# A change to a kernel

A Trainium2 kernel in raw Bass. Each change is traced through the code before it is run; then its result is given, and at the end why.

## The inputs

From the reference program:

~~~python
D_MODEL = 1024
BATCH = 1
SEQ = 512
DEPTH = 2
GRID_W = 64
CTX_LEN = 256
N_EVEN = (DEPTH + 1) // 2
N_ODD = DEPTH // 2
RNN_WIDTH = D_MODEL // 2
LRU_HEADS = 8
LRU_HEAD_DIM = RNN_WIDTH // LRU_HEADS
LRU_CONV = 4
LRU_C = 8.0
LRU_A_MIN = 0.9
LRU_A_MAX = 0.999
HYENA_WIDTH = D_MODEL // 2
HYENA_ORDER = 2
HYENA_SHORT_CONV = 3
FILTER_EMB = 33
FILTER_HIDDEN = 64
HYENA_DECAY_TARGET = 1e-2
HYENA_FAST_PCT = 0.3
HYENA_SLOW_PCT = 1.5
HYENA_SHIFT = 0.05
IN_WIDTH = 2 * RNN_WIDTH + (HYENA_ORDER + 1) * HYENA_WIDTH
CONF_KERNEL = 31
N_EXPERTS = 16
EC_CAPACITY = 2
EXPERT_FF = 1024
N_MOD = 6
EPS = 1e-6
DEPTH_2 = 1
N_MIXERS = 4
MIX_WIDTH = 256
HEAD_DIM = 64
N_HEADS = 4
NORM_EPS = 1e-6
NEG_INF = -1e30
GDN_CONV = 4
GDN_CHUNK = 64
SG_CHUNK = 128
SG_GROUPS = 4
SG_GROUP_DIM = MIX_WIDTH // SG_GROUPS
RWKV_DECAY_RANK = 64
RWKV_A_RANK = 64
RWKV_GN_EPS = 64e-5
RW_WIDTH = 3 * MIX_WIDTH + RWKV_DECAY_RANK + RWKV_A_RANK
NSA_KV_DIM = HEAD_DIM
NSA_CMP_LEN = 32
NSA_SEL_BLOCK = 64
def setup_inputs(seed=0):
    out = dict(first_inputs(seed))
    for name, value in second_inputs(seed + 1).items():
        if name != "x":
            out[name + "_2"] = value
    return out
def setup_inputs(seed=0):
    import zlib
    import numpy as np
    out = dict(_drawn_inputs(seed))
    spreads = {}
    factors = {'conv_a_b': 2.772,
     'lru_br': 51.932,
     'lru_bi': 27.395,
     'conv_b_b': 6.671,
     'filt_freq': 2.904,
     'cf_b1': 8.0,
     'cf_dw_b': 7.293,
     'cf_ln_b': 8.0,
     'cf_b2': 8.0,
     'sg_ln_gain_2': 4.685,
     'sg_ln_bias_2': 32.819,
     'sg_b_s_2': 3.004,
     'rw_w_up_2': 3.293,
     'rw_a0_2': 5.545,
     'rw_k_k_2': 136.26,
     'rw_k_a_2': 3.283,
     'rw_gn_bias_2': 8.0,
     'nsa_cmp_pos_2': 4.99,
     'gdn_norm_2': 2.736,
     'rw_gn_gain_2': 2.978}
    for name, (base, spread) in spreads.items():
        noise = np.random.default_rng([zlib.crc32(name.encode()), seed]).standard_normal(out[name].shape)
        drawn = base * np.exp(spread * noise) if base else spread * noise
        out[name] = jnp.asarray(drawn.astype(out[name].dtype))
    for name, factor in factors.items():
        out[name] = (out[name] * factor).astype(out[name].dtype)
    return out
~~~

## The kernel

This version passes the check below. Parts that the changes do not touch are left out, as marked.

~~~python
import math
import numpy as np
import concourse.bass as bass
from concourse import mybir
F32 = mybir.dt.float32
ALU = mybir.AluOpType
ACT = mybir.ActivationFunctionType
AXX = mybir.AxisListType.X
P = 128
T = 512
D = 1024
KD = D // P
NT = T // P
TC = 256
NE = 16
NPAIR = NE // 2
CAP = 2 * T // NE
# ... lines 18 to 50 left out
CONST = [("ident", 128), ("ones", 128), ("sign", 128), ("signs", 1), ("blk1", 128), ("i64", 64), ("strict", 64), ("incl", 64),
         ("level", LEVELS * 64), ("reset", 512), ("sela", 256), ("selb", 256),
         ("iota", 128), ("dist", 512), ("distw", 384), ("cdist", 4 * 32), ("cseen", 4),
# ... lines 54 to 60 left out
def shape_constants():
# ... lines 62 to 80 left out
    put("iota", np.tile(np.arange(P)[None, :] % 64 + 1, (P, 1)))
    m = np.arange(512)[None, :]
    d = p + 384 - m
    put("dist", np.where(d >= 0, d, BIG))
# ... lines 85 to 132 left out
class Kernel:
# ... lines 134 to 153 left out
        self.bank = [nc.alloc_psum_tensor(f"bank{i}", [P, 512], F32) for i in range(8)]
# ... lines 155 to 167 left out
    def at(self, name):
        sem, value = self.known[name] if self.known else ("vector", 1)
        return self.sem(sem), value
    def vec(self, ins, name=None):
        ins.then_inc(*self.up("vector", name))
        self.nc.vector.wait_ge(self.sems["vector"], self.count["vector"])
    def act(self, ins, name=None):
        ins.then_inc(*self.up("scalar", name))
        self.nc.scalar.wait_ge(self.sems["scalar"], self.count["scalar"])
    def mm(self, out, lhsT, rhs, start=True, stop=True):
        return self.nc.tensor.matmul(out, lhsT, rhs, start=start, stop=stop, skip_group_check=True)
    def turn(self, out, in_, n=P):
        return self.nc.tensor.transpose(out, in_, self.con("ident", 0, n, 0, n))
# ... lines 181 to 186 left out
    def con(self, name, i=0, n=None, p0=0, p1=P):
        o = COFF[name] + i
        return self.C[p0:p1, o:o + (n if n is not None else dict(CONST)[name] - i)]
# ... lines 190 to 219 left out
def strips_tensor(k, name, c, kd, src, b):
    t = k.nc.tensor
    t.wait_ge(*k.at(f"{name}.sq{c}"))
    for g in range(4):
        ins = k.mm(k.bank[b][32 * g:32 * g + 32, 0:P], k.con("ones", 0, 32), src[:, g * P:(g + 1) * P], c == 0, c == kd - 1)
    ins.then_inc(*k.up("tensor", f"{name}.sum{c}"))
def square_scalar(k, name, c, dst, src, ready, scale=1.0):
    k.nc.scalar.wait_ge(*k.at(ready))
    k.act(k.nc.scalar.activation(dst, src, ACT.Square, scale=scale), f"{name}.sq{c}")
def root_table_scalar(k):
    k.act(k.nc.scalar.activation(k.SM[:, 63:64], k.con("ones", 0, 1), ACT.Sqrt))
# ... lines 231 to 237 left out
def apart_vector(k, name, i=0, rows=None, strip="strip"):
    rows = k.RT[:, i, :] if rows is None else rows
    k.vec(k.nc.vector.tensor_tensor(fm3(k.RS[i][:, :], 4), rows.unsqueeze(1).broadcast_to([P, 4, P]),
                                    k.con(strip).unsqueeze(2).broadcast_to([P, 4, P]), ALU.mult), f"{name}.strips")
# ... lines 242 to 245 left out
def spread_tensor(k, name, b, i=0):
    t = k.nc.tensor
    t.wait_ge(*k.at(f"{name}.strips"))
    k.mm(k.bank[b][:, :], k.con("ones"), k.RS[i][:, :]).then_inc(*k.up("tensor", f"{name}.spread"))
# ... lines 250 to 253 left out
        k.vec(v.scalar_tensor_tensor(out=dst(c), in0=src(c), scalar=k.GA[:, slot, c:c + 1], in1=k.bank[b][:, :],
                                     op0=ALU.mult, op1=ALU.mult), f"{name}.scaled{c}")
# ... lines 256 to 266 left out
def rms_tensor(k, name, kd, n, b=7):
    for c in range(kd):
        k.nc.tensor.wait_ge(*k.at(f"{name}.sq{c}"))
        k.mm(k.bank[b][:, 0:n], k.con("ones"), k.SQ[:, c % 2, 0:n], c == 0, c == kd - 1).then_inc(
# ... lines 271 to 286 left out
        k.act(k.nc.scalar.activation(dst(c), dst(c), ACT.Identity, bias=shift(c)), f"{name}.shifted{c}")
# ... lines 288 to 293 left out
def project_steps(k, name, sources, free=(None, None)):
    p = k.nc.sync
    for i, src in enumerate(sources):
# ... lines 297 to 335 left out
    def product(dst, w, y, start=True):
# ... lines 337 to 387 left out
def pair_vector(k, f, name, i, gate, last):
# ... lines 389 to 391 left out
    def add(x, y, e, done=None):
        g = gate(2 * i + e)
# ... lines 394 to 418 left out
def dwconv_vector(k, dst, src, n, wname, w0, stride, ntap, lead, bname=None, b0=0, name=None):
# ... lines 420 to 445 left out
        k.vec(v.scalar_tensor_tensor(out=tmp3, in0=tmp3, scalar=1.0 / d, in1=tmp2, op0=ALU.add, op1=ALU.mult))
    k.vec(v.scalar_tensor_tensor(out=tmp, in0=tmp3, scalar=1.0, in1=tmp, op0=ALU.add, op1=ALU.mult))
    k.vec(v.tensor_scalar(x, x, 0.0, None, ALU.max))
    k.vec(v.scalar_tensor_tensor(out=x, in0=tmp, scalar=2.0, in1=x, op0=ALU.mult, op1=ALU.add), f"{name}.softplus")
# ... lines 450 to 483 left out
def turned_tensor(k, g, rows):
    k.nc.tensor.wait_ge(*k.at("consts"))
    k.nc.tensor.wait_ge(*k.at(f"ad.rows{g}"))
    for j in range(4):
        ins = k.turn(k.bank[4 + g % 2][:, j * P:(j + 1) * P], rows[:, j * P:(j + 1) * P])
# ... lines 489 to 530 left out
        at = Place(k.nc, k.base)
# ... lines 532 to 565 left out
    t, bank = k.nc.tensor, k.bank
# ... lines 567 to 582 left out
def taps_tensor(k, f, o):
    t, bank = k.nc.tensor, k.bank
    for n in range(2):
# ... lines 586 to 593 left out
        for q, left in enumerate((f.hid[:, 1, cols], f.back[:, cols])):
# ... lines 595 to 598 left out
def bins_tensor(k, f, o):
    t, bank = k.nc.tensor, k.bank
    t.wait_ge(*k.at(f"sp.parts{o}.1"))
    for j in range(9):
# ... lines 603 to 605 left out
        if j < 8:
# ... lines 607 to 609 left out
            if j < 2:
                ins = k.mm(b[:, :], k.con("sign", 0, P, 0, 1), f.edge[:, :], False, True)
        else:
            for n in range(2):
                k.mm(b[0:1, :], k.con("signs"), f.parts[:, 0, n, :], n == 0, False)
            ins = k.mm(b[0:1, :], k.con("ones", 0, 1, 0, 1), f.edge[:, :], False, True)
# ... lines 616 to 624 left out
    k.vec(v.scalar_tensor_tensor(out=dst, in0=q, scalar=-c1, in1=dst, op0=ALU.mult, op1=ALU.add))
    k.vec(v.scalar_tensor_tensor(out=dst, in0=q, scalar=-(2 * math.pi - c1), in1=dst, op0=ALU.mult, op1=ALU.add))
    k.vec(v.tensor_scalar(dst, dst, 3.1415925, -3.1415925, ALU.min, ALU.max), name)
def spectrum_vector(k, m, f):
    v, bank = k.nc.vector, k.bank
# ... lines 630 to 660 left out
    v, bank, q, parts = k.nc.vector, k.bank, f.q, f.parts
# ... lines 662 to 679 left out
    k.vec(k.nc.vector.scalar_tensor_tensor(out=dst, in0=src, scalar=k.GA[:, slot, c:c + 1], in1=r, op0=ALU.mult, op1=ALU.mult),
          f"{name}.scaled{c}")
# ... lines 682 to 722 left out
        ins = k.mm(k.bank[b][:, :], k.W[:, n % 2, c, :], k.H[:, c, :], c == 0, c == KD - 1)
# ... lines 724 to 730 left out
        ins = k.mm(k.bank[6][:, 0:TC], k.W[:, n % 2, c, :], m.xc[:, c, :], c == 0, c == KD - 1)
# ... lines 732 to 738 left out
    t, bank = k.nc.tensor, k.bank
# ... lines 740 to 747 left out
    s, bank = k.nc.scalar, k.bank
# ... lines 749 to 767 left out
    k.vec(v.scalar_tensor_tensor(out=s, in0=a, scalar=1.0, in1=s, op0=ALU.add, op1=ALU.mult))
    k.vec(v.scalar_tensor_tensor(out=h, in0=a, scalar=1.0, in1=h, op0=ALU.add, op1=ALU.mult))
# ... lines 770 to 786 left out
def hyena_turn_tensor(k, m, o):
    t, bank = k.nc.tensor, k.bank
    for c in range(KR):
# ... lines 790 to 792 left out
        for q in range(2):
            for n in range(2):
                ins = k.turn(bank[2 * q + n][:, c * P:(c + 1) * P], m.xz[o][:, c, q, n * P:(n + 1) * P])
# ... lines 796 to 802 left out
    t, bank = k.nc.tensor, k.bank
# ... lines 804 to 814 left out
    v, bank, kf, sd = k.nc.vector, k.bank, m.kf, m.sd
# ... lines 816 to 828 left out
    t, bank = k.nc.tensor, k.bank
# ... lines 830 to 842 left out
    k.vec(v.scalar_tensor_tensor(out=front, in0=front, scalar=bias, in1=b[:, 0:TC], op0=ALU.mult, op1=ALU.add))
    k.vec(v.scalar_tensor_tensor(out=back, in0=back, scalar=bias, in1=b[:, 0:TC], op0=ALU.mult, op1=ALU.add))
# ... lines 845 to 862 left out
        ins = k.mm(k.bank[4 + i % 4][:, :], out_weights(k, m, i % 3)[:, c, :], m.pr[:, 4 + c, :], c == 0, c == KD - 1)
# ... lines 864 to 887 left out
        k.vec(v.scalar_tensor_tensor(out=k.X[:, i, :], in0=k.bank[4 + i % 4][:, :], scalar=k.MOD[:, 0, 16 + i, 0:1],
                                     in1=k.X[:, i, :], op0=ALU.mult, op1=ALU.add), f"wo.out{i}")
# ... lines 890 to 975 left out
    for n in range(KR):
        v.wait_ge(*k.at(f"cc{n}.mm"))
        dwconv_vector(k, m.ra[:, n, :], k.bank[6][:, 0:TC], TC, "conv_a_w", n, KR, 4, 1, "conv_a_b", n,
                      f"cc.conv{n}")
        v.wait_ge(*k.at(f"in{n}.mm"))
        dwconv_vector(k, m.pr[:, KR + n, :], k.bank[7][:, :], T, "conv_a_w", n, KR, 4, 1, "conv_a_b", n, f"cx.conv{n}")
        if n >= 2:
            for d in range(2):
                unit_vector(k, m, n - 2, d)
        if n == 0:
            mods_vector(k, 1)
    chains = {4: [(2, 0), (2, 1)], 5: [(3, 0), (3, 1)]} | {6 + 2 * i + d: [(4 + i, d)] for i in range(KR) for d in range(2)}
    for n in range(KR, 16):
        v.wait_ge(*k.at(f"in{n}.mm"))
        c = n - KR
        dwconv_vector(k, m.pr[:, 8 + c, :], k.bank[6 + n % 2][:, :], T, "conv_b_w", c, 12, 3, 1, "conv_b_b", c, f"in{n}.out")
        if c < KR:
            folded_vector(k, m, 0, c)
        for u, d in chains.get(n, ()):
            unit_vector(k, m, u, d)
        if n in ROWS_BEHIND:
            next(rows)
    next(rows)
    next(rows)
    hyena_products_vector(k, m, 0)
    next(rows)
    next(rows)
    for c in range(KR):
        hyena_out_vector(k, m, 0, c)
        folded_vector(k, m, 1, c)
    hyena_products_vector(k, m, 1)
    all_steps(rows)
    for c in range(KR):
        gated_vector(k, m, c)
    for c in range(KR):
        hyena_out_vector(k, m, 1, c)
    out_vector(k, m, experts)
    v.wait_ge(*k.at("consts.more"))
    fence(k, "layer0", "vector")
def gated_vector(k, m, c):
    k.nc.vector.wait_ge(*k.at(f"in{16 + c}.out"))
    k.vec(k.nc.vector.tensor_tensor(m.pr[:, KR + c, :], m.pr[:, KR + c, :], m.pr[:, c, :], ALU.mult), f"ya{c}")
def mixer0_scalar(k, m):
    s = k.nc.scalar
    filter_loads(k, m)
    s.wait_ge(*k.at("vecs"))
    s.wait_ge(*k.at("cond.clear"))
    k.act(s.activation(k.cs[:, :, 0], k.vector_of("c", 0, 8), ACT.Silu))
    k.act(s.activation(k.cs[:, :, 1], k.vector_of("c_ctx", 0, 8), ACT.Silu), "cond")
    softplus_scalar(k, "rate", k.SPL[:, 0, :], k.SPL[:, 1, :])
    weave(None, steps_of(KD + 1), spectrum_scalar(k, m, m.filters))
    for j in range(9):
        kept_scalar(k, m, 1, j)
    s.wait_ge(*k.at("rate"))
    for u in range(2 * KR):
        unit_scalar(k, m, u)
    for o in range(2):
        hyena_turn_scalar(k, m, o)
        for c in (2 * o, 2 * o + 1):
            s.wait_ge(*k.at(f"in{16 + c}.mm"))
            k.act(s.activation(m.pr[:, c, :], k.bank[6 + c % 2][:, :], ACT.Gelu_apprx_tanh), f"in{16 + c}.out")
    root_table_scalar(k)
    for c in range(KD):
        square_scalar(k, "e0.n", c, k.H[:, c, :], k.X[:, c, :], f"wo.out{c}")
    s.wait_ge(*k.at("consts.more"))
    fence(k, "layer0", "scalar")
NEARLIER = 3
class Experts:
    def __init__(self, k, layer):
        L, at = f"_{layer}", Place(k.nc, k.base)
        self.layer, self.name = layer, f"e{layer}"
        ring = at.sb("experts" + L, [P, NRING - 1, 4, FF])
        self.ht = at.sb("h_tm" + L, [P, NT, D])
        self.told = at.sb("probs" + L, [P, NT, NE + 1])
        self.pb = self.told[:, :, 0:NE]
        self.sl = at.sb("slots" + L, [P, NT, NE])
        self.wk = k.W[0:NE, 0, :, :].rearrange("p (s k) c -> p s (k c)", s=2)
        self.mx = at.sb("max8" + L, [NE, 8])
        self.pm = at.sb("pick" + L, [P, NT, 2, CAP])
        self.pt, self.tok = k.R, k.mrow
# ... lines 1056 to 1061 stand in the diff
        self.rg = top.sb("router_gain" + L, [P, KD + 1, 32])
        self.sh = top.sb("router_shift" + L, [P, NE])
        self.raw = top.sb("raw" + L, [P, P + NE])
        self.rs = top.sb("roots" + L, [P, NT])
        self.xs = k.W[:, 1, :, :]
        self.ring = [ring[:, n, :, :] for n in range(NRING - 1)]
        self.ring += [k.H[:, :, :].rearrange("p (k c) t -> p k (c t)", k=4)]
        self.hs = k.SQ
        up = [(i, q, e, j) for i in range(NPAIR) for e in range(2) for j in range(2) for q in (1, 3)]
        down = [(i, 2, e, j) for i in range(NPAIR) for j in range(2) for e in range(2)]
        self.order = sorted(up + down, key=lambda x: x[0])
        self.unit = {x: n for n, x in enumerate(self.order)}
    def used(self, n):
        i, q, e, j = self.order[n]
        return f"{self.name}.down{i}.{j}" if q == 2 else f"{self.name}.up{i}.{e}.{j}.{q}"
def router_sync(k, m):
    k.nc.sync.dma_start(m.rt[:, :, :], k.a["router"][m.layer].rearrange("p (k e) -> p k e", k=KD)).then_inc(
        *k.up("router", f"{m.name}.router", 16))
def unit_sync(k, m, n):
    i, q, e, j = m.order[n]
    src = k.a[f"exp_w{q}"][m.layer].rearrange("e j p (k f) -> e j p k f", k=4)[2 * i + e, j]
    k.nc.sync.dma_start(m.ring[n % NRING], src).then_inc(*k.up(f"ring{n % NRING}", f"{m.name}.w{n}", 16))
def experts_sync(k, m, first):
    for n in range(first, len(m.order)):
        if n >= NRING:
            k.nc.sync.wait_ge(*k.at(m.used(n - NRING)))
        unit_sync(k, m, n)
def router_vector(k, m):
    v = k.nc.vector
    gain_vector(k, 2, "norm2_g", 8 * m.layer, m.layer, 32)
    k.vec(v.memset(m.rg[:, :, :], 0.0))
    k.vec(v.memset(m.rg[:, KD, NE:32], 1.0))
    v.wait_ge(*k.at(f"{m.name}.router"))
    shift = k.MOD[:, m.layer, 24:24 + KD, 0].unsqueeze(2).broadcast_to([P, KD, NE])
    k.vec(v.tensor_tensor(m.rg[:, 0:KD, 0:NE], m.rt[:, :, :], shift, ALU.mult))
    k.vec(v.tensor_reduce(m.sh[:, :], m.rg[:, 0:KD, 0:NE].rearrange("p k e -> p e k"), AXX, ALU.add))
    k.vec(v.tensor_tensor(m.rg[:, 0:KD, 0:NE], m.rt[:, :, :], k.GA[:, 2, :].unsqueeze(2).broadcast_to([P, KD, NE]), ALU.mult),
          f"{m.name}.gains")
def route_sums_tensor(k, m, c, squares):
    t, b = k.nc.tensor, k.bank[2]
    t.wait_ge(*k.at(f"{m.name}.n.sq{c}"))
    if c == 0:
        t.wait_ge(*k.at(f"{m.name}.gains"))
    for left, src in ((m.rg[:, c, :], k.X[:, c, :]), (m.rg[:, KD, :], squares)):
        for g in range(4):
            ins = k.mm(b[32 * g:32 * g + 32, 0:P], left, src[:, g * P:(g + 1) * P], c == 0 and src is not squares,
                       c == KD - 1 and src is squares)
    if c == 0:
        ins = k.mm(b[:, P:P + NE], k.con("ones"), m.sh[:, :], False, True)
    ins.then_inc(*k.up("tensor", f"{m.name}.n.sum{c}"))
def route_tensor(k, m):
    t, bank, name = k.nc.tensor, k.bank, m.name
    t.wait_ge(*k.at(f"{name}.raw"))
    k.turn(bank[1][:, 0:P], m.raw[:, 0:P]).then_inc(*k.up("tensor", f"{name}.columns"))
    tokens_tensor(k, m, 0)
    t.wait_ge(*k.at(f"{name}.softmax"))
    for n in range(NT):
        ins = k.turn(bank[2][0:NE, n * P:(n + 1) * P], m.pb[:, n, :])
# ... lines 1120 to 1128 stand in the diff
    t = k.nc.tensor
    for h in range(2):
        if n >= 2:
            t.wait_ge(*k.at(f"{m.name}.ht{n - 2}.{h}"))
        for c in range(4):
            ins = k.turn(k.bank[4 + (2 * n + h) % 4][:, c * P:(c + 1) * P], k.X[:, 4 * h + c, n * P:(n + 1) * P])
        ins.then_inc(*k.up("tensor", f"{m.name}.h_tm{n}.{h}"))
def route_scalar(k, m):
    s, bank, name = k.nc.scalar, k.bank, m.name
    s.wait_ge(*k.at(f"{name}.mean"))
    k.act(s.activation(m.rs[:, :], m.rs[:, :], ACT.Sqrt), f"{name}.root")
    k.act(s.activation(k.SM[:, 62:63], k.con("ones", 0, 1), ACT.Exp))
    s.wait_ge(*k.at(f"{name}.centred"))
    k.act(s.activation(m.pb[:, :, :], m.pb[:, :, :], ACT.Exp), f"{name}.exp")
    for n in range(NT):
        for h in range(2):
            s.wait_ge(*k.at(f"{name}.h_tm{n}.{h}"))
            k.act(s.activation(m.ht[:, n, 512 * h:512 * h + 512], bank[4 + (2 * n + h) % 4][:, :], ACT.Identity,
                               scale=m.rs[:, n:n + 1]), f"{name}.ht{n}.{h}")
def route_vector(k, m):
    v, bank, name, SM = k.nc.vector, k.bank, m.name, k.SM
    v.wait_ge(*k.at(f"{name}.n.sum{KD - 1}"))
    k.vec(v.tensor_copy(m.raw[:, :], bank[2][:, 0:P + NE]), f"{name}.raw")
    v.wait_ge(*k.at(f"{name}.columns"))
    lg = bank[1][:, 0:P].rearrange("p (n e) -> p n e", n=NT)
    pr = m.pb[:, :, :]
    k.vec(v.tensor_scalar(m.rs[:, :], lg[:, :, NE], 1.0 / D, EPS, ALU.mult, ALU.add), f"{name}.mean")
    v.wait_ge(*k.at(f"{name}.root"))
    k.vec(v.reciprocal(m.rs[:, :], m.rs[:, :]))
    k.vec(v.tensor_tensor(pr, lg[:, :, 0:NE], m.rs[:, :].unsqueeze(2).broadcast_to([P, NT, NE]), ALU.mult))
    k.vec(v.tensor_tensor(pr, pr, m.raw[:, P:P + NE].unsqueeze(1).broadcast_to([P, NT, NE]), ALU.add))
    k.vec(v.tensor_reduce(SM[:, 0:NT], pr, AXX, ALU.max))
    k.vec(v.tensor_tensor(pr, pr, SM[:, 0:NT].unsqueeze(2).broadcast_to([P, NT, NE]), ALU.subtract), f"{name}.centred")
    k.vec(v.memset(m.pt[:, :], 1.0))
    v.wait_ge(*k.at(f"{name}.exp"))
# ... lines 1164 to 1195 stand in the diff
        k.vec(v.tensor_copy(g[r, 1:2], b[r, 2 * i + e:2 * i + e + 1]), f"{m.name}.gate{i}" if e else None)
def give_vector(k, m, i):
    g = m.gate[:, i % 2, :]
# ... lines 1199 to 1209 stand in the diff
    for c in range(4 * h, 4 * h + 4):
        k.act(k.nc.scalar.activation(m.xs[:, c, :], k.bank[6 + h][:, (c % 4) * P:(c % 4 + 1) * P], ACT.Identity,
                                     bias=k.MOD[:, m.layer, 24 + c, 0:1], scale=k.GA[:, 2, c:c + 1]),
              f"{m.name}.xs{i}.{h}" if c % 4 == 3 else None)
# ... lines 1214 to 1219 stand in the diff
            for c in range(4):
                for f in range(2):
                    ins = k.mm(k.bank[2 - 2 * e + q][HALVES[f], :], m.xs[:, 4 * j + c, 64 * e:64 * e + 64],
                               m.ring[n % NRING][:, c, 512 * f:512 * f + 512], j + c == 0, j == 1 and c == 3)
            ins.then_inc(*k.up("tensor", m.used(n)))
def up_scalar(k, m, i, e):
    k.nc.scalar.wait_ge(*k.at(m.used(m.unit[i, 3, e, 1])))
    k.act(k.nc.scalar.activation(m.hs[:, e, :], k.bank[2 - 2 * e][:, :], ACT.Silu), f"{m.name}.silu{i}.{e}")
def up_vector(k, m, i, e):
    v = k.nc.vector
    v.wait_ge(*k.at(f"{m.name}.silu{i}.{e}"))
    k.vec(v.tensor_tensor(m.hs[:, e, :], m.hs[:, e, :], k.bank[3 - 2 * e][:, :], ALU.mult), f"{m.name}.hs{i}.{e}")
def hidden_tensor(k, m, i, e):
    t, bank = k.nc.tensor, k.bank
    t.wait_ge(*k.at(f"{m.name}.hs{i}.{e}"))
    for c in range(4):
        ins = k.turn(bank[2 + e][:, c * P:(c + 1) * P], m.hs[:, e, c * P:(c + 1) * P])
    ins.then_inc(*k.up("tensor", f"{m.name}.hidden{i}.{e}"))
def hidden_scalar(k, m, i, e):
    k.nc.scalar.wait_ge(*k.at(f"{m.name}.hidden{i}.{e}"))
    k.act(k.nc.scalar.copy(m.hst[:, e, :, :], fm3(k.bank[2 + e][:, :], 4)), f"{m.name}.hst{i}.{e}")
def scatter_tensor(k, m, i, chunks=range(KD), behind=None):
    t = k.nc.tensor
    t.wait_ge(*k.at(f"{m.name}.yy{i}.1"))
    t.wait_ge(*k.at(f"{m.name}.pt{i}"))
    for c in chunks:
        if c >= 2:
            t.wait_ge(*k.at(f"{m.name}.add{i}.{c - 2}"))
        k.mm(k.bank[4 + c % 2][:, :], m.yy[:, c * P:(c + 1) * P], m.pt[:, :]).then_inc(*k.up("tensor", f"{m.name}.scatter{i}.{c}"))
        if behind:
            behind(c)
def scatter_vector(k, m, i, chunks=range(KD)):
    v = k.nc.vector
    for c in chunks:
        v.wait_ge(*k.at(f"{m.name}.scatter{i}.{c}"))
        k.vec(v.scalar_tensor_tensor(out=k.X[:, c, :], in0=k.bank[4 + c % 2][:, :], scalar=k.MOD[:, m.layer, 40 + c, 0:1],
                                     in1=k.X[:, c, :], op0=ALU.mult, op1=ALU.add), f"{m.name}.add{i}.{c}")
def down_tensor(k, m, i):
    t = k.nc.tensor
    t.wait_ge(*k.at(f"{m.name}.hst{i}.1"))
    for j in range(2):
        slot = [m.unit[i, 2, e, j] for e in range(2)]
        for e in range(2):
            t.wait_ge(*k.at(f"{m.name}.w{slot[e]}"))
        for c in range(4):
            kk = 4 * j + c
            for f in range(2):
                for e in range(2):
                    ins = k.mm(k.bank[f][HALVES[e], :], m.hst[:, e, kk % 4, 64 * (kk // 4):64 * (kk // 4) + 64],
                               m.ring[slot[e] % NRING][:, c, 512 * f:512 * f + 512], kk == 0, kk == 7)
        ins.then_inc(*k.up("tensor", f"{m.name}.down{i}.{j}"))
# ... lines 1271 to 1288 stand in the diff
        if more:
            gather_tensor(k, m, i + 1, 0)
        hidden_tensor(k, m, i, 1)
        if i:
            scatter_tensor(k, m, i - 1, range(6, KD))
        if more:
            gather_tensor(k, m, i + 1, 1)
        down_tensor(k, m, i)
    scatter_tensor(k, m, NPAIR - 1, behind=behind)
    fence(k, m.name, "tensor")
def experts_vector(k, m, ahead=None):
# ... lines 1300 to 1309 stand in the diff
        if i + 1 < NPAIR:
            places_vector(k, m, i + 1)
        if i:
            scatter_vector(k, m, i - 1, range(4))
# ... lines 1314 to 1320 stand in the diff
    fence(k, m.name, "vector")
def experts_scalar(k, m, behind):
    s = k.nc.scalar
    route_scalar(k, m)
    gather_scalar(k, m, 0, 0)
    gather_scalar(k, m, 0, 1)
    for i in range(NPAIR):
        up_scalar(k, m, i, 0)
        up_scalar(k, m, i, 1)
        hidden_scalar(k, m, i, 0)
        if i + 1 < NPAIR:
            gather_scalar(k, m, i + 1, 0)
        hidden_scalar(k, m, i, 1)
        if i + 1 < NPAIR:
            gather_scalar(k, m, i + 1, 1)
        s.wait_ge(*k.at(f"{m.name}.down{i}.1"))
        for f in range(2):
            k.act(s.copy(m.yy[:, 512 * f:512 * f + 512], k.bank[f][:, :]), f"{m.name}.yy{i}.{f}")
    root_table_scalar(k)
    for c in range(KD):
        behind(c, f"{m.name}.add{NPAIR - 1}.{c}")
    fence(k, m.name, "scalar")
class Conformer:
    def __init__(self, k):
        at = Place(k.nc, k.base)
        self.wm = at.sb("cf_wmod", [P, 14, 2048])
        self.y = at.sb("cf_y", [P, KD, T])
        self.gs = at.sb("cf_sig", [P, T])
        self.u = at.sb("cf_in", [P, T])
        self.rows = at.sb("cf_rows", [P, 512])
        self.fast = Pairs(k, Place(k.nc, k.base + 8 * 8192), "c2", ((0, 1), (6, 7)))
def mixer1_sync(k, m, experts):
    rows, slots = adaln_sync(k, m.wm, NEARLY, len(ROWS)), m.wm.shape[1]
    for i, _ in enumerate(project_steps(k, "c1", [k.blocks("cf_w1", c + KD * q) for c in range(KD) for q in range(2)])):
        if i < slots:
            next(rows)
    blocks = pairs_sync(k, m.fast, "c2", [k.blocks("cf_w2", c) for c in range(KD)], (f"c1.mm{2 * KD - 1}", f"ad.row{NEARLY + 13}"))
    next(blocks)
    all_steps(rows)
    router_sync(k, experts)
    k.nc.sync.wait_ge(*k.at(f"ad.row{NEARLY + 7}"))
    for n in range(1, 4):
        unit_sync(k, experts, n)
    next(blocks)
    k.nc.sync.wait_ge(*k.at(f"ad.row{len(ROWS) - 1}"))
    unit_sync(k, experts, 0)
    all_steps(blocks)
def mixer1_tensor(k, m, experts):
    t, bank = k.nc.tensor, k.bank
    spread_tensor(k, "c0", 2)
    rows = adaln_tensor(k, m.wm, k.cs, NEARLY, len(ROWS), m.rows)
    def means(i):
        if i % 2 and i > 1:
            strips_tensor(k, "cm", i // 2 - 1, KD, m.y[:, i // 2 - 1, :], 3)
    project_tensor(k, "c1", 2 * KD, lambda c: k.H[:, c, :], T, means, "c0.shifted")
    for _ in range(KD):
        next(rows)
    strips_tensor(k, "cm", KD - 1, KD, m.y[:, KD - 1, :], 3)
    next(rows)
    next(rows)
    spread_tensor(k, "cm", 2)
    for c in range(KD):
        strips_tensor(k, "cn", c, KD, k.H[:, c, :], 6)
        if c % 2:
            next(rows)
    next(rows)
    spread_tensor(k, "cn", 7)
    next(rows)
    def squares(i):
        if i == 0:
            all_steps(rows)
        for c in (2 * i - 2, 2 * i - 1) if i else ():
            route_sums_tensor(k, experts, c, m.y[:, c, :])
    pairs_tensor(k, m.fast, "c2", k.H, KD // 2, squares, "cf.ready")
    squares(KD // 2)
    fence(k, "layer1", "tensor")
def mixer1_scalar(k, m):
    s = k.nc.scalar
    strips_scalar(k, "c0")
    modulate_scalar(k, "c0", lambda c: k.MOD[:, 1, c, 0:1], lambda c: k.H[:, c, :])
    for i in range(KD):
        s.wait_ge(*k.at(f"c1.out{2 * i + 1}"))
        k.act(s.activation(m.gs[:, :], m.gs[:, :], ACT.Sigmoid), f"cf.gate{i}")
# ... lines 1404 to 1418 left out
def mixer1_vector(k, m, experts):
    v, bank, u, gs = k.nc.vector, k.bank, m.u, m.gs
# ... lines 1421 to 1425 left out
    for i in range(KD):
# ... lines 1427 to 1431 left out
        v.wait_ge(*k.at(f"cf.gate{i}"))
# ... lines 1433 to 1464 left out
class Second:
    def __init__(self, k):
        at = Place(k.nc, k.base)
        self.pj = at.sb("proj2", [P, NPROJ, T])
        self.sl = at.sb("proj2_small", [96, T])
# ... lines 1470 to 1483 left out
        self.at, self.til, self.qt, self.aq, self.kh = (d.sb("delta_" + n, [P, 4, T]) for n in ("at", "til", "qt", "aq", "kh"))
# ... lines 1485 to 1500 left out
        self.pt = n.sb("scores_t", [P, 2, 8 * P])
# ... lines 1502 to 1517 left out
    def product(dst, w, x, start=True):
# ... lines 1519 to 1551 left out
def fast_scalar(k, m):
    s, early = k.nc.scalar, early_scalar(k, m)
    s.wait_ge(*k.at("small.mm"))
    k.act(s.copy(m.sl[:, :], k.bank[6][0:96, :]), "small.raw")
# ... lines 1556 to 1602 left out
def early_vector(k, m):
    v, PJ, SL, SM = k.nc.vector, m.pj, m.sl, k.SM
# ... lines 1605 to 1614 left out
    k.vec(v.tensor_tensor_scan(t1, k.con("reset", p1=4), x, 0.0, ALU.mult, ALU.add))
# ... lines 1616 to 1627 left out
        k.vec(v.scalar_tensor_tensor(out=y, in0=lw, scalar=k.vector_of("rw_mu_2", c), in1=y, op0=ALU.mult, op1=ALU.add),
              f"rw.mixed{c}")
        if c % 2 or c == 6:
            yield
def early_scalar(k, m):
    s, PJ, SL, SM = k.nc.scalar, m.pj, m.sl, k.SM
# ... lines 1634 to 1655 left out
class Gates:
# ... lines 1657 to 1680 left out
    def empty(self):
        j, k = self.full, self.k
        if j is not None and self.engine == "scalar":
# ... lines 1684 to 1688 left out
            s.dma_start(k.a["gates"][j], k.SQ[:, u, :]).then_inc(*k.up(f"gate{u}", f"gates.stored{j}", 16))
# ... lines 1690 to 1698 left out
def gates_sync(k):
    p = k.nc.sync
    for j, i in enumerate(Gates.ORDER):
        p.wait_ge(*k.at(f"gates.mm{j - 2}" if j >= 2 else "small.mm"))
        p.dma_start(k.W[:, j % 2, :, :], k.blocks("w_in_2", i)).then_inc(*k.up(f"w{j % 2}", f"gates.w{j}", 16))
def masked(k, dst, ps, mask, name=None):
# ... lines 1705 to 1707 left out
def head_sums_tensor(k, name, after, src, b):
    k.nc.tensor.wait_ge(*k.at(after))
    k.mm(k.bank[b][:, :], k.con("blk1"), src).then_inc(*k.up("tensor", name))
# ... lines 1711 to 1715 left out
        ins = k.mm(k.bank[b][32 * g:32 * g + 32, 0:P], m.heads[:, 32 * i:32 * i + 32], src[:, g * P:(g + 1) * P], i == 0, last)
# ... lines 1717 to 1733 left out
def head_square_scalar(k, name, after, dst, src, scale=1.0):
    k.nc.scalar.wait_ge(*k.at(after))
    k.act(k.nc.scalar.activation(dst, src, ACT.Square, scale=scale), name)
# ... lines 1737 to 1739 left out
    k.vec(v.scalar_tensor_tensor(out=x, in0=k.bank[b][:, :], scalar=-1.0 / HD, in1=x, op0=ALU.mult, op1=ALU.add),
          f"{name}.centred{i}")
# ... lines 1742 to 1744 left out
    k.vec(v.scalar_tensor_tensor(out=x, in0=x, scalar=gain, in1=k.bank[b][:, :], op0=ALU.mult, op1=ALU.mult), f"{name}.scaled{i}")
# ... lines 1746 to 1751 left out
def to_rows_tensor(k, name, b, src, dst=HALVES):
    for n in range(NCH):
        for r, o in zip(HALVES, dst):
            ins = k.mm(k.bank[b][o, n * CH:(n + 1) * CH], src[r, n * CH:(n + 1) * CH], k.con("i64")[r, :])
# ... lines 1756 to 1763 left out
def gdn_prepare_tensor(k, m, filler):
    t, bank, PJ, SL = k.nc.tensor, k.bank, m.pj, m.sl
# ... lines 1766 to 1778 left out
    for p in range(2):
        q, key, val = PJ[:, p, :], PJ[:, 2 + p, :], PJ[:, 4 + p, :]
        t.wait_ge(*k.at("gp0.done" if p else "gp.scaled3"))
        k.mm(bank[0][:, :], k.con("sela", p * P, P, 0, 4), SL[0:4, :])
        k.mm(bank[1][:, :], k.con("selb", p * P, P, 32, 36), SL[32:36, :]).then_inc(*k.up("tensor", f"gp{p}.spread"))
# ... lines 1784 to 1796 left out
def gdn_prepare_scalar(k, m, filler):
    s, PJ, SL, SM = k.nc.scalar, m.pj, m.sl, k.SM
# ... lines 1799 to 1820 left out
def gdn_prepare_vector(k, m):
    v, bank, PJ, SL, SM = k.nc.vector, k.bank, m.pj, m.sl, k.SM
# ... lines 1823 to 1835 left out
    for p in range(2):
# ... lines 1837 to 1841 left out
        k.vec(v.tensor_tensor(fm3(E, NCH), fm3(B, NCH), k.con("i64").unsqueeze(1).broadcast_to([P, NCH, CH]), ALU.mult))
# ... lines 1843 to 1850 left out
        k.vec(v.scalar_tensor_tensor(out=m.til[:, p, :], in0=key, scalar=-1.0, in1=B, op0=ALU.mult, op1=ALU.mult))
# ... lines 1852 to 1859 left out
        k.vec(v.scalar_tensor_tensor(out=E, in0=E, scalar=-1.0, in1=BB, op0=ALU.mult, op1=ALU.mult))
        masked(k, m.at[:, p, :], E, k.con("strict"))
# ... lines 1862 to 1864 left out
        masked(k, m.aq[:, p, :], E, k.con("incl"), f"gp{p}.done")
# ... lines 1866 to 1895 left out
    t, bank, PJ = k.nc.tensor, k.bank, m.pj
# ... lines 1897 to 1930 left out
    s, bank, PJ = k.nc.scalar, k.bank, m.pj
# ... lines 1932 to 1957 left out
def rwkv_prepare_vector(k, m):
    v, bank, PJ = k.nc.vector, k.bank, m.pj
# ... lines 1960 to 1963 left out
    for p in range(2):
# ... lines 1965 to 1970 left out
        k.vec(v.tensor_tensor_scan(L, k.con("reset"), lw, 0.0, ALU.mult, ALU.add))
        v.wait_ge(*k.at(f"rp.spread{p}"))
        k.vec(v.scalar_tensor_tensor(out=kk, in0=key, scalar=k.vector_of("rw_k_k_2", p), in1=bank[6][:, :], op0=ALU.mult, op1=ALU.mult))
        k.vec(v.tensor_scalar(e, aa, 1.0, k.vector_of("rw_k_a_2", p), ALU.subtract, ALU.mult))
        k.vec(v.scalar_tensor_tensor(out=key, in0=e, scalar=1.0, in1=key, op0=ALU.add, op1=ALU.mult))
        k.vec(v.tensor_tensor(aa, aa, kk, ALU.mult))
        k.vec(v.scalar_tensor_tensor(out=e, in0=r, scalar=k.vector_of("rw_r_k_2", p), in1=key, op0=ALU.mult, op1=ALU.mult),
              f"rp{p}.rk")
# ... lines 1979 to 1984 left out
        k.vec(v.scalar_tensor_tensor(out=til, in0=kk, scalar=-1.0, in1=lw, op0=ALU.mult, op1=ALU.mult))
# ... lines 1986 to 2000 left out
        masked(k, m.at[:, 2 + p, :], bank[5][:, :], k.con("strict"), f"rp{p}.at")
        yield
        v.wait_ge(*k.at(f"rp{p}.m2"))
        masked(k, m.aak[:, p, :], bank[6][:, :], k.con("strict"), f"rp{p}.aak")
        yield
        v.wait_ge(*k.at(f"rp{p}.m3"))
        masked(k, m.aq[:, 2 + p, :], bank[4][:, :], k.con("incl"))
        yield
        v.wait_ge(*k.at(f"rp{p}.m4"))
        masked(k, m.ark[:, p, :], bank[5][:, :], k.con("incl"), f"rp{p}.done")
# ... lines 2011 to 2044 left out
        k.vec(v.scalar_tensor_tensor(out=y, in0=y, scalar=k.vector_of("rw_gn_bias_2", p), in1=m.ys[:, 6 + p, :],
                                     op0=ALU.add, op1=ALU.add))
# ... lines 2047 to 2052 left out
        self.tm, self.tt, self.mm, self.lt = (PJ[:, n:n + 4, :] for n in (8, 12, 16, 0))
# ... lines 2054 to 2065 left out
def take_tensor(k, b):
    one = k.con("ident", 0, 32)
    k.mm(k.bank[b][0:32, 0:1], one, one[:, 0:1])
def level_vector(k, m, d, p, level, name):
    mask = k.con("level", level * CH, CH)
    k.vec(k.nc.vector.tensor_tensor(fm3(d.lt[:, p, :], NCH), fm3(m.at[:, p, :], NCH),
                                    mask.unsqueeze(1).broadcast_to([P, NCH, CH]), ALU.mult), name)
def levels_tensor(k, m, d):
    t = k.nc.tensor
    for p in range(4):
        t.wait_ge(*k.at(f"lv0.below{p}"))
        for n in range(NCH):
            c = slice(n * CH, (n + 1) * CH)
            for r in HALVES:
                k.mm(k.bank[p][r, c], d.lt[r, p, c], k.con("i64")[r, :])
        for r, o in zip(HALVES, OTHERS):
            ins = k.mm(k.bank[4 + p][o, :], k.con("i64")[r, :], d.lt[r, p, :])
# ... lines 2083 to 2109 left out
def levels_vector(k, m, d):
    v = k.nc.vector
    eye = k.con("i64").unsqueeze(1).broadcast_to([P, NCH, CH])
# ... lines 2113 to 2129 left out
    t, bank = k.nc.tensor, k.bank
# ... lines 2131 to 2170 left out
def chunks_scalar(k, m, d, filler):
    s = k.nc.scalar
    for n in range(NCH):
# ... lines 2174 to 2177 left out
        for p, y in enumerate((0, 1, 4, 5)):
# ... lines 2179 to 2181 left out
    v, bank = k.nc.vector, k.bank
# ... lines 2183 to 2198 left out
def spatial_tensor(k, m, filler):
    t, bank, PJ = k.nc.tensor, k.bank, m.pj
# ... lines 2201 to 2213 left out
    for n in range(NT):
        if n >= 2:
            t.wait_ge(*k.at(f"sp.v{n - 2}"))
        for c in range(2):
            ins = k.turn(bank[1 + n % 2][:, c * P:(c + 1) * P], PJ[:, SV + c, n * P:(n + 1) * P])
# ... lines 2219 to 2223 left out
    for c in range(2):
        for j, r in enumerate(HALVES):
            k.mm(fm3(bank[4 + c][r, :], NT), k.con("ones", 0, 64, 0, 1),
                 m.bs[:, 2 * c + j, :].unsqueeze(1).broadcast_to([1, NT, P]), True, False)
        for n in range(NT):
            for j, r in enumerate(HALVES):
                k.mm(bank[4 + c][r, n * P:(n + 1) * P], m.vt[:, n, (2 * c + j) * 64:(2 * c + j + 1) * 64],
                     m.ws[:, 2 * c + j, :], False, True)
        one = k.con("ident", 0, 32)
# ... lines 2233 to 2253 left out
def spatial_vector(k, m):
    v, bank, PJ = k.nc.vector, k.bank, m.pj
    v.wait_ge(*k.at("sp.ws"))
    k.vec(v.tensor_tensor(m.ws[:, :, :], m.ws[:, :, :], k.con("tril").unsqueeze(1).broadcast_to([P, 4, P]), ALU.mult), "sp.w")
# ... lines 2258 to 2276 left out
def keys_tensor(k, m):
# ... lines 2278 to 2280 left out
    for n in range(NT):
        b = bank[NBANKS[n]]
        for q in range(2):
            k.turn(b[:, q * P:(q + 1) * P], PJ[:, NKV + 1 + q, n * P:(n + 1) * P])
        ins = k.turn(b[:, 256:352], m.sl[:, n * P:(n + 1) * P], 96)
# ... lines 2286 to 2303 left out
def keys_scalar(k, m):
    s = k.nc.scalar
    k.act(s.activation(m.sl[64:96, :], m.sl[64:96, :], ACT.Sigmoid), "ky.sigmoid")
# ... lines 2307 to 2315 left out
def keys_vector(k, m):
# ... lines 2317 to 2321 left out
    for c in range(2):
        for e, r in enumerate(HALVES):
# ... lines 2324 to 2327 left out
    for n in range(NT):
# ... lines 2329 to 2333 left out
        k.vec(v.tensor_scalar(dst[:, :, 2:3], src[:, :, 0:1], k.con("cseen", n, 1), None, ALU.mult))
# ... lines 2335 to 2358 left out
def scores_tensor(k, m, n):
# ... lines 2360 to 2368 left out
    for e, r in enumerate(HALVES):
        k.mm(score_banks(k, n, e)[0][:, 0:n1 * P], q[r, :], m.ks[r, 0:n1 * P])
    for e, r in enumerate(HALVES):
        _, b, o = score_banks(k, n, e)
        k.mm(b[:, o:o + n2 * P], q[r, :], m.kw[r, (c + 1 - n2) * P:(c + 1) * P], o == 0)
    for e, r in enumerate(HALVES):
        ins = k.mm(score_banks(k, n, e)[1][:, 384:384 + NCMP], q[r, :], m.kc[r, 0:NCMP], n >= 2)
    ins.then_inc(*k.up("tensor", f"at{n}.scores"))
def turned_weights_tensor(k, m, n):
# ... lines 2378 to 2382 left out
    for e in range(2):
        for j, (o, w, _) in enumerate(blocks_of(m, c)[2]):
            ins = k.turn(bank[4 + 2 * e + j // 4][0:w, (j % 4) * P:(j % 4 + 1) * P], m.sc[:, u + e, o:o + w])
        ins.then_inc(*k.up("tensor", f"at{n}.turned{e}"))
def mixed_tensor(k, m, n):
# ... lines 2388 to 2391 left out
    for j, (o, w, val) in enumerate(blocks):
        for e, r in enumerate(HALVES):
            ins = k.mm(bank[4][r, 0:P], val, m.pt[0:w, e, j * P:(j + 1) * P], j == 0, j == len(blocks) - 1)
# ... lines 2395 to 2417 left out
def biased_vector(k, m, n):
# ... lines 2419 to 2422 left out
    cd = k.con("cdist").rearrange("p (q n) -> p q n", q=4)
    v.wait_ge(*k.at(f"at{n}.scores"))
    for e in range(2):
        (b0, b1, o), sc, ms = score_banks(k, n, e), m.sc[:, u + e, :], m.ms[:, u + e, :]
        slope = SLOPES[2 * hp + e]
        for b, dst, ps, far in ((0, sc[:, 0:n1], b0[:, 0:n1], k.con("dist", 384 - P * c, n1)),
                                (1, sc[:, 512:512 + n2], b1[:, o:o + n2], k.con("distw", 384 - n2, n2)),
# ... lines 2430 to 2432 left out
def weights_vector(k, m, n):
# ... lines 2434 to 2439 left out
    for b, (lo, hi) in enumerate(spans_of(c)):
# ... lines 2441 to 2468 left out
def exponentials_scalar(k, m, n):
    s = k.nc.scalar
    c, hp, u = UNITS[n]
    for e in range(2):
        for b, (lo, hi) in enumerate(spans_of(c)):
# ... lines 2474 to 2477 left out
def turned_weights_scalar(k, m, n):
# ... lines 2479 to 2481 left out
    for e in range(2):
        bb, pt = (k.bank[4 + 2 * e], k.bank[5 + 2 * e]), m.pt[:, e, :]
        s.wait_ge(*k.at(f"at{n}.turned{e}"))
        for o in range(0, j, 4):
            w = min(4, j - o)
            k.act(s.copy(pt[:, o * P:(o + w) * P], bb[o // 4][:, 0:w * P]))
        k.act(s.copy(pt[0:NCMP, j * P:(j + 1) * P], bb[j // 4][0:NCMP, (j % 4) * P:(j % 4 + 1) * P]), f"at{n}.pt{e}")
# ... lines 2489 to 2628 left out
def two_norms_vector(k):
    v, bank, r = k.nc.vector, k.bank, k.RT[:, 0, :]
    v.wait_ge(*k.at(f"n1.sum{KD - 1}"))
    k.vec(v.tensor_scalar(r, bank[3][:, 0:P], 1.0 / D, k.con("eps16"), ALU.mult, ALU.add), "n1.mean")
# ... lines 2633 to 2640 left out
def small_vector(k, m):
    v, bank = k.nc.vector, k.bank
    v.wait_ge(*k.at("small.raw"))
    k.vec(v.tensor_tensor(m.sl[:, :], m.sl[:, :], bank[5][0:96, :], ALU.mult))
# ... lines 2645 to 2726 left out
def arrange(inp):
# ... lines 2728 to 2755 left out
    f["router"] = np.ascontiguousarray(A["router"].reshape(2, KD, P, NE).transpose(0, 2, 1, 3).reshape(2, P, -1))
    for n in ("exp_w1", "exp_w3", "exp_w2"):
        f[n] = A[n].reshape(2, NE, 2, 4, P, FF).transpose(0, 1, 2, 4, 3, 5).reshape(2, NE, 2, P, 4 * FF)
# ... lines 2759 to 2791 left out
~~~

## The check

Each version is built for the chip and then run in the instruction-level simulator with its race detector on. The run must end, and the outputs must be finite and agree with the reference within bounds. A version can fail by a data race, a semaphore race, a deadlock, NaN or inf, wrong values, a read of memory that it has not written, or a refusal by the build. The simulator fills memory that was never written with NaN and refuses most reads of bytes that still belong to an earlier tile.

## Change 1, to the kernel above

~~~diff
--- before.py
+++ after.py
@@ -1056,6 +1056,7 @@
         self.gate = at.sb("gate" + L, [P, 2, 2])
         self.hst = at.sb("hs_t" + L, [P, 2, 4, P])
         self.yy = at.sb("y" + L, [P, D])
+        self.pm0 = self.yy[:, 0:512].rearrange("p (n e c) -> p n e c", n=NT, e=2)
         top = Place(k.nc, (k.nc.sbuf_usable_end - 2560) // 32 * 32)
         assert at.next <= top.next
         self.rt = top.sb("router" + L, [P, KD, NE])
@@ -1120,9 +1121,10 @@
     ins.then_inc(*k.up("tensor", f"{name}.probs"))
     for n in range(1, NT):
         tokens_tensor(k, m, n)
-    t.wait_ge(*k.at(f"{name}.ranks"))
-    for n in range(NT):
-        ins = k.turn(bank[3][:, n * NE:(n + 1) * NE], m.wk[:, 0, n * P:(n + 1) * P], NE)
+    for q, r in enumerate(("chosen", "ranks")):
+        t.wait_ge(*k.at(f"{name}.{r}"))
+        for n in range(NT):
+            ins = k.turn(bank[3][:, 64 * q + n * NE:64 * q + (n + 1) * NE], m.wk[:, 1 - q, n * P:(n + 1) * P], NE)
     ins.then_inc(*k.up("tensor", f"{name}.slots"))
     t.wait_ge(*k.at(f"{name}.ht{NT - 1}.1"))
 def tokens_tensor(k, m, n):
@@ -1164,32 +1166,37 @@
     k.vec(v.tensor_reduce(SM[:, 8:8 + NT], pr, AXX, ALU.add))
     k.vec(v.reciprocal(SM[:, 8:8 + NT], SM[:, 8:8 + NT]))
     k.vec(v.tensor_tensor(pr, pr, SM[:, 8:8 + NT].unsqueeze(2).broadcast_to([P, NT, NE]), ALU.mult), f"{name}.softmax")
-    k.vec(v.tensor_tensor_scan(m.tok[:, :], m.pt[:, :], m.pt[:, :], -1.0, ALU.mult, ALU.add))
-    for n in range(NT):
-        k.vec(v.tensor_copy(m.told[:, n, NE:NE + 1], k.con("dist", 384 - P * n, 1)))
     v.wait_ge(*k.at(f"{name}.probs"))
     wk = m.wk
     for r in range(CAP // 8):
         left = wk[:, r % 2, :] if r else bank[2][0:NE, :]
         k.vec(v.max(m.mx[:, :], left))
         k.vec(v.match_replace(wk[:, (r + 1) % 2, :], m.mx[:, :], left, -1.0))
-    k.vec(v.tensor_scalar(wk[:, 1, :], wk[:, 0, :], -1.0, None, ALU.is_equal))
-    k.vec(v.tensor_tensor_scan(wk[:, 0, :], m.pt[0:NE, :], wk[:, 1, :], 0.0, ALU.mult, ALU.add))
-    k.vec(v.tensor_tensor(wk[:, 0, :], wk[:, 0, :], wk[:, 1, :], ALU.mult), f"{name}.ranks")
+    k.vec(v.tensor_scalar(wk[:, 1, :], wk[:, 0, :], -1.0, None, ALU.is_equal), f"{name}.chosen")
+    k.vec(v.tensor_tensor_scan(wk[:, 0, :], m.pt[0:NE, :], wk[:, 1, :], 0.0, ALU.mult, ALU.add), f"{name}.ranks")
     v.wait_ge(*k.at(f"{name}.slots"))
-    k.vec(v.tensor_copy(m.sl[:, :, :], bank[3][:, 0:NT * NE].rearrange("p (n e) -> p n e", n=NT)))
+    chosen, ranks = (bank[3][:, 64 * q:64 * q + 64].rearrange("p (n e) -> p n e", n=NT) for q in range(2))
+    k.vec(v.tensor_copy(m.sl[:, :, :], chosen))
+    k.vec(v.tensor_tensor(m.sl[:, :, :], m.sl[:, :, :], ranks, ALU.mult))
+def tell_vector(k, m):
+    v = k.nc.vector
+    k.vec(v.tensor_tensor_scan(m.tok[:, :], m.pt[:, :], m.pt[:, :], -1.0, ALU.mult, ALU.add))
+    for n in range(NT):
+        k.vec(v.tensor_copy(m.told[:, n, NE:NE + 1], k.con("dist", 384 - P * n, 1)))
+def picked(m, i):
+    return m.pm if i else m.pm0
 def pick_vector(k, m, i):
     iota = k.con("iota", 0, CAP).unsqueeze(1).unsqueeze(1).broadcast_to([P, NT, 2, CAP])
     so = m.sl[:, :, 2 * i:2 * i + 2].unsqueeze(3).broadcast_to([P, NT, 2, CAP])
-    k.vec(k.nc.vector.tensor_tensor(m.pm[:, :, :, :], iota, so, ALU.is_equal), f"{m.name}.pick{i}")
+    k.vec(k.nc.vector.tensor_tensor(picked(m, i)[:, :, :, :], iota, so, ALU.is_equal), f"{m.name}.pick{i}")
 def places_tensor(k, m, i):
-    t = k.nc.tensor
+    t, b = k.nc.tensor, k.bank[7 if i else 5]
     t.wait_ge(*k.at(f"{m.name}.pick{i}"))
     for n in range(NT):
-        ins = k.mm(k.bank[7][:, 0:NE + 1], m.pm[:, n, :, :].rearrange("p e c -> p (e c)"), m.told[:, n, :], n == 0, n == NT - 1)
+        ins = k.mm(b[:, 0:NE + 1], picked(m, i)[:, n, :, :].rearrange("p e c -> p (e c)"), m.told[:, n, :], n == 0, n == NT - 1)
     ins.then_inc(*k.up("tensor", f"{m.name}.found{i}"))
 def places_vector(k, m, i):
-    v, b, g = k.nc.vector, k.bank[7], m.gate[:, i % 2, :]
+    v, b, g = k.nc.vector, k.bank[7 if i else 5], m.gate[:, i % 2, :]
     v.wait_ge(*k.at(f"{m.name}.found{i}"))
     k.vec(v.tensor_copy(g[:, 0:1], b[:, NE:NE + 1]))
     for e, r in enumerate(HALVES):
@@ -1199,11 +1206,11 @@
     k.vec(k.nc.vector.tensor_scalar(m.pt[:, :], m.tok[:, :], g[:, 0:1], g[:, 1:2], ALU.is_equal, ALU.mult), f"{m.name}.pt{i}")
 def gather_tensor(k, m, i, h):
     t, b = k.nc.tensor, k.bank[6 + h]
-    t.wait_ge(*k.at(f"{m.name}.gate{i}"))
+    t.wait_ge(*k.at(f"{m.name}.gate{i}" if i else f"{m.name}.pick0"))
     for c in range(4 * h, 4 * h + 4):
         dst = b[:, (c % 4) * P:(c % 4 + 1) * P]
         for n in range(NT):
-            ins = k.mm(dst, m.ht[:, n, c * P:(c + 1) * P], m.pm[:, n, :, :], n == 0, n == NT - 1)
+            ins = k.mm(dst, m.ht[:, n, c * P:(c + 1) * P], picked(m, i)[:, n, :, :], n == 0, n == NT - 1)
     ins.then_inc(*k.up("tensor", f"{m.name}.gather{i}.{h}"))
 def gather_scalar(k, m, i, h):
     k.nc.scalar.wait_ge(*k.at(f"{m.name}.gather{i}.{h}"))
@@ -1214,6 +1221,8 @@
 def up_tensor(k, m, i, e):
     t = k.nc.tensor
     for j in range(2):
+        if e == 0:
+            t.wait_ge(*k.at(f"{m.name}.xs{i}.{j}"))
         for q, w in ((0, 1), (1, 3)):
             n = m.unit[i, w, e, j]
             t.wait_ge(*k.at(f"{m.name}.w{n}"))
@@ -1271,18 +1280,18 @@
 def experts_tensor(k, m, behind):
     t, bank = k.nc.tensor, k.bank
     route_tensor(k, m)
-    places_tensor(k, m, 0)
     gather_tensor(k, m, 0, 0)
     gather_tensor(k, m, 0, 1)
     for i in range(NPAIR):
         more = i + 1 < NPAIR
-        t.wait_ge(*k.at(f"{m.name}.xs{i}.1"))
         up_tensor(k, m, i, 0)
         if more:
             places_tensor(k, m, i + 1)
         if i:
             scatter_tensor(k, m, i - 1, range(4))
         up_tensor(k, m, i, 1)
+        if i == 0:
+            places_tensor(k, m, 0)
         hidden_tensor(k, m, i, 0)
         if i:
             scatter_tensor(k, m, i - 1, range(4, 6))
@@ -1300,10 +1309,10 @@
     v = k.nc.vector
     route_vector(k, m)
     pick_vector(k, m, 0)
-    places_vector(k, m, 0)
-    give_vector(k, m, 0)
+    pick_vector(k, m, 1)
+    tell_vector(k, m)
     for i in range(NPAIR):
-        if i + 1 < NPAIR:
+        if i and i + 1 < NPAIR:
             v.wait_ge(*k.at(f"{m.name}.gather{i}.1"))
             pick_vector(k, m, i + 1)
         up_vector(k, m, i, 0)
@@ -1314,7 +1323,9 @@
         up_vector(k, m, i, 1)
         if i:
             scatter_vector(k, m, i - 1, range(4, KD))
-            give_vector(k, m, i)
+        else:
+            places_vector(k, m, 0)
+        give_vector(k, m, i)
     if ahead:
         ahead()
     scatter_vector(k, m, NPAIR - 1)
~~~

### Trace

**Step 1, the hunks.**
- `Experts`: `pm0` views `yy[:, 0:512]` as [P, 4, 2, 64].
- `route_tensor`: eight transposes into bank 3, columns 64q + 16n, behind `chosen` and `ranks`.
- `route_vector`: the `tok` scan and the four `told` column copies leave; `chosen` is named; the product moves to `m.sl`.
- `tell_vector` (new): writes `m.tok` and `m.told[:, n, NE:NE + 1]`.
- `picked`, `pick_vector`, `places_*`: pair 0 uses `pm0` and bank 5, others `pm` and bank 7.
- `gather_tensor`: pair 0 waits `pick0` instead of `gate0`.
- `up_tensor`: for e = 0 it waits `xs{i}.{j}` per half.
- `experts_tensor`: `places_tensor(0)` moves behind `up_tensor(0, 1)`.
- `experts_vector`: `pick0`, `pick1`, tell; `places_vector(0)` and `give_vector(0)` move into trip 0.

**Step 2, the view.** CAP = 2·512/16 = 64, so NT·2·CAP = 512, exactly the slice. No allocation grows. `yy` is next written by `s.copy(m.yy[:, 512 * f:...])` behind `down0.1`. On TensorE, gather 0 and places 0 are issued before down 0. The Trainium skill's TensorE page has matmuls complete in program order, so `down0.1` implies both reads of `pm0` are over. Stationary reads by LDWEIGHTS precede their own matmuls too.

**Step 3, chosen and ranks.** With CAP // 8 = 8 rounds, the last (r = 7) reads `wk[:, 1]` and writes `wk[:, 0]`. `is_equal` writes `wk[:, 1]` and signals `chosen`. Tensor then reads `wk[:, 1 - 0]` while vector's scan also only reads it and writes `wk[:, 0]`. Tensor reads `wk[:, 0]` only after `ranks`, and the former in-place product is gone. Columns are 0..63 for q = 0 and 64..127 for q = 1. Transposes are [16, 128] to [128, 16], each standing alone, with nothing accumulated. Vector touches bank 3 only after `slots`, carried by the last transpose.

The copy of `chosen` and the multiply by `ranks` each have one PSUM input, which is legal. Chosen × inclusive count gives 1..64 or 0, as before. Does `up_tensor(0, 0)`, writing banks 2 and 3, meet that reading? It waits `xs0.0`, which needs `gather0.0`, which waits `pick0`, behind both reads of bank 3. That chain closes it.

**Step 4, bank 5 for pair 0.** `tokens_tensor` used banks 4 to 7; `t.wait_ge(... ht{NT - 1}.1)` puts scalar's reads behind. `places_vector(0)` reads bank 5 after `found0`. The next writer is scatter 0 at c = 1, and `scatter_tensor` waits `pt0`, signalled after `places_vector(0)` by `give_vector(0)`. Ordered.

**Step 5, bank 7 for pair 1.** `places_tensor(1)` follows `up_tensor(0, 0)`, whose j = 1 half waits `xs0.1`, after scalar read bank 7. Gather 1.1 rewrites it behind `gate1`, which follows vector's reads of it.

**Step 6, pm and gate slots.** `pick1` writes `m.pm`, which pair 0 no longer reads. `pick2` at i = 1 waits `gather1.1`; places 1 was issued earlier on tensor. Gate slot 1 is filled in trip 0 by `places_vector(1)`, slot 0 by `places_vector(0)`, and `give_vector(0)` reads slot 0 before trip 1 fills it for pair 2. In a middle trip, i = 3, slots are 1 for give and 0 for places 4. At i = 7 no pick is made. The values hold.

**Step 7, the moved told writes.** Who orders the last column of `told` before its first reader? The vector sequence is now:
`pick_vector(k, m, 0)`, `pick_vector(k, m, 1)`, `tell_vector(k, m)`.
Call vector's count at `pick1` V. The scan raises it to V + 1, and the four copies to V + 2 .. V + 5.

The reader is `k.mm(b[:, 0:NE + 1], ..., m.told[:, n, :], ...)`, all 17 columns. The first call on tensor is `places_tensor(k, m, 1)` in trip 0. Its only wait is `pick1`, value V. It is therefore satisfied before any `told` column copy has begun.

**Step 8, any indirect order?** Tensor's waits before that call, from `slots` on:
- `ht3.1`: scalar, depending on `h_tm` and the roots, earlier than `pick0`.
- `pick0`: value V − 1.
- `xs0.0`, `xs0.1`: scalar, waiting `gather0.0` and `gather0.1`; `gather_scalar` has no vector wait behind `pick0`.
- `w` waits for ring slots: DMA loads, whose reuse waits are on tensor names through `m.used`.
- `pick1`: V.

None covers V + 2 .. V + 5. Then `up_tensor(0, 1)` has only `w` waits, since its xs wait is limited to `e == 0`. `places_tensor(0)` waits `pick0`, lower still, so it too reads `told` unordered. The first tensor wait beyond is `hs0.0` in `hidden_tensor`, after both readers. The removed block used to stand before `probs`, `ranks` and the pick, so every pick wait covered it.

**Step 9, does time hide it?** The gathers, scalar work and up matmuls likely take longer than a 512-element scan and four tiny copies, so values may well come out right. That is duration, not order: a delayed vector engine lets tensor read a half-written column. A race detector looks for the missing ordering. A truly early read could also meet bytes that still belong to an earlier tile, but that needs an adverse schedule.

**Step 10, tok and pt.** The scan reads `m.pt` as ones; the first overwrite is `give_vector(0)`, later on vector. `tok` is read only by give, same engine, with a wait after each `k.vec`. `scatter_tensor` reads `pt` behind `pt{i}`. `give_vector(1)` in trip 1 comes after `scatter_vector(0, ...4..7)`, so pair 0's matmuls on `pt` are done.

**Step 11, deadlock.** In trip 0 vector waits `silu0.0`, `found1`, `silu0.1`, `found0`; tensor issues up 0.0, places 1, up 0.1, places 0 without needing later vector work. Then `hs0.0` is met, as is `gate1` for gather 1. No cycle. The xs buffer is rewritten only after gather 1.0, behind up 0.1.

**Step 12, weighing.** Build, shapes, banks and progress hold. The one fault is vector's write of `told[:, n, NE]` against tensor's read in `places_tensor(1)`, and again in `places_tensor(0)`, ordered by no semaphore on any schedule. Wrong values or a read of bytes of an earlier tile would need an unlucky timing. The forecast is a reported data race on `probs_0` in the first expert layer.

Verdict before the run: it fails with a data race (chance of passing: 8 in 100).

### Result

The version failed with a data race.

~~~text
RaceCondition: Single-core race (core 0)
READ(probs_0_77) without proper synchronization with prior op WRITE(probs_0_77) which is DVE instruction #448, but this READ is only synchronized with DVE instructions through #446.
Prior Instruction I-1148 : DVE TensorCopy wait:S[vector]>=447 out=[dt.float32@probs_0_77_set+16:[[68, 128], [1, 1]]] in=[dt.float32@consts_set+2625:[[3406, 128], [1, 1]]]  update:S[vector]++1
Current Instruction I-7305 :  PE Matmult wait:S[vector]>=446 out=[dt.float32@bank7_set:[[512, 128], [1, 17]]] in=[dt.float32@probs_0_77_set:[[68, 128], [1, 17]], dt.float32@pick_0_80_set:[[512, 128], [1, 128]]] start_tensor_calc=True stop_tensor_calc=False tile_size=(128, 128) tile_position=(0, 0) 
~~~

## Trying a fix

Steps 7 and 8 found this fault: the PE read is `places_tensor(k, m, 1)` waiting for vector 446, V at `pick1`. DVE #448 is the first `told` copy, itself waiting for the scan at 447. A repair has to place all four copies before the counted `pick1`.

~~~diff
--- before.py
+++ after.py
@@ -1310,6 +1310,6 @@
     route_vector(k, m)
     pick_vector(k, m, 0)
+    tell_vector(k, m)
     pick_vector(k, m, 1)
-    tell_vector(k, m)
     for i in range(NPAIR):
         if i and i + 1 < NPAIR:
~~~

With `tell_vector` between the two picks, `pick1` completes after all four `told` copies. The wait in `places_tensor(k, m, 1)` then covers them, and `places_tensor(k, m, 0)` comes later on the same tensor queue. `pick0` still precedes the tell, so gather 0 stays free of it. No wait is added, and the five moved vector operations wait only for vector's own work, so no new cycle arises. The remaining risk is a second race behind this one, perhaps where `pm0` reuses `yy`; the printed chains order it. Chance of passing: 91 in 100.

The patched version passed the check.

The pass confirms that the swap cures the race, in the simulator with its detector; the patched version was not run on a chip. "A repair has to place all four copies before the counted `pick1`" is too strong: a named signal on the last copy, awaited in `places_tensor`, is another place to mend. `pick1` now follows five more vector operations. Its first tensor reader needs the four `told` copies anyway, but not the scan, whose `tok` only `give_vector` reads. `pick0` and gather 0 still do not wait for any of the five.

## Why change 1 failed

The rule is that of the Trainium skill's overview: engines run in parallel and are ordered only through semaphores, so a count awaited by TensorE covers VectorE's work up to that count and nothing after it. In the passing kernel the `told` copies stood before `probs` and the picks on the vector queue, so `pick0` already covered them. A chip has the same gap. Whether the long gathers would hide it there is not run.

The trace in hindsight. Steps 7 and 8 decided the case, and they hold: the message has the distance from V to V + 2. It reports pair 1's reader in bank 7 and not pair 0's; step 8's finding that `places_tensor(0)` was unordered too follows from the code. In the patched version the later wait of pair 1 covers both, because both calls stand on one tensor queue in that order. Step 9's estimate that duration might hide the fault is a guess about time, not run. The pass of the patched version supports the checks of banks 3, 5 and 7 and of `pm0` in the simulator only.

To carry over. When writes or reads move to a later place on one engine's queue, recount the value that each conflicting access on another engine waits for. A wait that used to cover them by queue position, here `pick0` and `pick1`, may now fall before them.
